# Reordering the first output projection's vector and tensor schedule, and sharing one set of PSUM banks between the Fourier phase and the second projection

A Trainium2 kernel in raw Bass, reviewed for correctness before it was run.

## The reference

~~~python
import jax, jax.numpy as jnp
from jax import lax
import numpy as np
D_MODEL = 1024
BATCH = 1
SEQ = 2048
DEPTH = 1
GRID_W = 64
NA_W = D_MODEL // 2
NA_HEAD_DIM = 64
NA_HEADS = NA_W // NA_HEAD_DIM
NA_KH = 8
NA_KW = 16
ML_W = D_MODEL // 2
ML_HEADS = 4
ML_HEAD_DIM = ML_W // ML_HEADS
MIX_W = NA_W + ML_W
ML_CHUNK = 64
CONV_W = 5
EPS = 1e-6
IN_SPLITS = (NA_W,) * 4 + (ML_W,) * 5 + (ML_HEADS,) * 4
IN_W = 4 * NA_W + 5 * ML_W + 4 * ML_HEADS
def rmsnorm(x, w):
    x32 = x.astype(jnp.float32)
    return x32 * lax.rsqrt(jnp.mean(x32 * x32, axis=-1, keepdims=True) + EPS) * w
def centred_short_conv(u, w, b):
    T = u.shape[1]
    pad = CONV_W // 2
    up = jnp.pad(u, ((0, 0), (pad, pad), (0, 0)))
    out = up[:, 0:T] * w[0]
    for j in range(1, CONV_W):
        out = out + up[:, j:j + T] * w[j]
    return out + b
def neighbourhood_attention(q, k, v, rpb):
    B, T, _ = q.shape
    rows = T // GRID_W
    kh = min(NA_KH, rows)
    def to_grid(t):
        return t.reshape(B, rows, GRID_W, NA_HEADS, NA_HEAD_DIM).transpose(0, 3, 1, 2, 4)
    qg = to_grid(q) * (NA_HEAD_DIM ** -0.5)
    kgrid, vgrid = to_grid(k), to_grid(v)
    r = jnp.arange(rows)
    row_idx = jnp.clip(r - kh // 2, 0, rows - kh)[:, None] + jnp.arange(kh)[None, :]
    kg = kgrid[:, :, row_idx]
    vg = vgrid[:, :, row_idx]
    col = jnp.arange(GRID_W)
    col_start = jnp.clip(col - NA_KW // 2, 0, GRID_W - NA_KW)
    col_mask = (col[None, :] >= col_start[:, None]) & (col[None, :] < col_start[:, None] + NA_KW)
    dy = row_idx - r[:, None] + NA_KH - 1
    dx = jnp.clip(col[None, :] - col[:, None], -(NA_KW - 1), NA_KW - 1) + NA_KW - 1
    bias = rpb[:, dy[:, None, :, None], dx[None, :, None, :]]
    s = jnp.einsum('bhrcd,bhrjkd->bhrcjk', qg, kg).astype(jnp.float32) + bias[None]
    s = jnp.where(col_mask[:, None, :], s, -jnp.inf)
    p = jax.nn.softmax(s.reshape(B, NA_HEADS, rows, GRID_W, kh * GRID_W), axis=-1).reshape(s.shape)
    o = jnp.einsum('bhrcjk,bhrjkd->bhrcd', p, vg)
    return o.transpose(0, 2, 3, 1, 4).reshape(B, T, NA_W)
def mlstm_chunkwise(q, k, v, i_pre, f_pre):
    B, H, T, d = q.shape
    L = ML_CHUNK
    nc = T // L
    q = q.reshape(B, H, nc, L, d)
    k = (k * (d ** -0.5)).reshape(B, H, nc, L, d)
    v = v.reshape(B, H, nc, L, d)
    i_pre = i_pre.reshape(B, H, nc, L)
    b = jnp.cumsum(jax.nn.log_sigmoid(f_pre).reshape(B, H, nc, L), axis=-1)
    b_last = b[..., -1]
    a = b_last[..., None] - b + i_pre
    def step(carry, inp):
        C, n, m = carry
        k_c, v_c, a_c, bl_c = inp
        m_new = jnp.maximum(bl_c + m, jnp.max(a_c, axis=-1))
        decay = jnp.exp(bl_c + m - m_new)
        w = jnp.exp(a_c - m_new[..., None])
        C_new = decay[..., None, None] * C + jnp.einsum('bhs,bhse,bhsd->bhed', w, v_c, k_c)
        n_new = decay[..., None] * n + jnp.einsum('bhs,bhsd->bhd', w, k_c)
        return (C_new, n_new, m_new), (C, n, m)
    init = (jnp.zeros((B, H, d, d), q.dtype), jnp.zeros((B, H, d), q.dtype), jnp.zeros((B, H), q.dtype))
    xs = (jnp.moveaxis(k, 2, 0), jnp.moveaxis(v, 2, 0), jnp.moveaxis(a, 2, 0), jnp.moveaxis(b_last, 2, 0))
    _, (C_prev, n_prev, m_prev) = lax.scan(step, init, xs)
    C_prev = jnp.moveaxis(C_prev, 0, 2)
    n_prev = jnp.moveaxis(n_prev, 0, 2)
    m_prev = jnp.moveaxis(m_prev, 0, 2)
    lower = jnp.tril(jnp.ones((L, L), dtype=bool))
    Dlog = jnp.where(lower, b[..., :, None] - b[..., None, :] + i_pre[..., None, :], -jnp.inf)
    m_inter = b + m_prev[..., None]
    m_t = jnp.maximum(m_inter, jnp.max(Dlog, axis=-1))
    S = jnp.einsum('bhntd,bhnsd->bhnts', q, k) * jnp.exp(Dlog - m_t[..., None])
    inter = jnp.exp(m_inter - m_t)
    num = jnp.einsum('bhnts,bhnse->bhnte', S, v) + inter[..., None] * jnp.einsum('bhned,bhntd->bhnte', C_prev, q)
    den = jnp.sum(S, axis=-1) + inter * jnp.einsum('bhnd,bhntd->bhnt', n_prev, q)
    h = num / jnp.maximum(jnp.abs(den), jnp.exp(-m_t))[..., None]
    return h.reshape(B, H, T, d)
def hybrid_mixer(h, w_in, b_in, conv_w, conv_b, rpb, ml_norm_w, w_out):
    B, T, _ = h.shape
    proj = h @ w_in + b_in
    split_idx = np.cumsum(IN_SPLITS)[:-1].tolist()
    (na_q, na_k, na_v, na_z, ml_q, ml_k, ml_v, ml_o, ml_z,
     i_f, f_f, i_b, f_b) = jnp.split(proj, split_idx, axis=-1)
    na_out = neighbourhood_attention(na_q, na_k, na_v, rpb) * jax.nn.silu(na_z)
    qk = jax.nn.silu(centred_short_conv(jnp.concatenate([ml_q, ml_k], axis=-1), conv_w, conv_b))
    mq, mk = jnp.split(qk, 2, axis=-1)
    def heads(t):
        return t.reshape(B, T, ML_HEADS, ML_HEAD_DIM).transpose(0, 2, 1, 3)
    mq, mk, mv = heads(mq), heads(mk), heads(ml_v)
    i_f, f_f, i_b, f_b = (g.transpose(0, 2, 1) for g in (i_f, f_f, i_b, f_b))
    h_fwd = mlstm_chunkwise(mq, mk, mv, i_f, f_f)
    flip = lambda t: jnp.flip(t, axis=2)
    h_bwd = flip(mlstm_chunkwise(flip(mq), flip(mk), flip(mv), flip(i_b), flip(f_b)))
    hm = (h_fwd + h_bwd).transpose(0, 2, 1, 3) * jax.nn.sigmoid(ml_o).reshape(B, T, ML_HEADS, ML_HEAD_DIM)
    mu = jnp.mean(hm, axis=-1, keepdims=True)
    var = jnp.mean(jnp.square(hm - mu), axis=-1, keepdims=True)
    hm = ((hm - mu) * lax.rsqrt(var + EPS)).reshape(B, T, ML_W) * ml_norm_w
    ml_out = hm * jax.nn.silu(ml_z)
    return jnp.concatenate([na_out, ml_out], axis=-1) @ w_out
def first_inputs(seed: int = 0) -> dict:
    key = jax.random.key(seed)
    ks = jax.random.split(key, 14)
    D = D_MODEL
    x = jax.random.normal(ks[0], (BATCH, SEQ, D), jnp.float32)
    c = jax.random.normal(ks[1], (BATCH, D), jnp.float32)
    w_ada = jax.random.normal(ks[2], (DEPTH, D, 3 * D), jnp.float32) * (0.5 * D ** -0.5)
    b_ada = jax.random.normal(ks[3], (DEPTH, 3 * D), jnp.float32) * 0.02
    norm_w = 1.0 + 0.1 * jax.random.normal(ks[4], (DEPTH, D), jnp.float32)
    w_in = jax.random.normal(ks[5], (DEPTH, D, IN_W), jnp.float32) * (D ** -0.5)
    n_main = 4 * NA_W + 5 * ML_W
    fgate_base = jnp.linspace(3.0, 6.0, ML_HEADS, dtype=jnp.float32)
    gk = jax.random.split(ks[6], 5)
    b_in = jnp.concatenate([
        0.02 * jax.random.normal(gk[0], (DEPTH, n_main), jnp.float32),
        0.1 * jax.random.normal(gk[1], (DEPTH, ML_HEADS), jnp.float32),
        fgate_base + 0.1 * jax.random.normal(gk[2], (DEPTH, ML_HEADS), jnp.float32),
        0.1 * jax.random.normal(gk[3], (DEPTH, ML_HEADS), jnp.float32),
        fgate_base + 0.1 * jax.random.normal(gk[4], (DEPTH, ML_HEADS), jnp.float32),
    ], axis=-1)
    conv_w = jax.random.normal(ks[7], (DEPTH, CONV_W, 2 * ML_W), jnp.float32) * (CONV_W ** -0.5)
    conv_b = 0.02 * jax.random.normal(ks[8], (DEPTH, 2 * ML_W), jnp.float32)
    rpb = 0.1 * jax.random.normal(ks[9], (DEPTH, NA_HEADS, 2 * NA_KH - 1, 2 * NA_KW - 1), jnp.float32)
    ml_norm_w = 1.0 + 0.1 * jax.random.normal(ks[10], (DEPTH, ML_W), jnp.float32)
    w_out = jax.random.normal(ks[11], (DEPTH, MIX_W, D), jnp.float32) * (MIX_W ** -0.5)
    final_norm_w = 1.0 + 0.1 * jax.random.normal(ks[12], (D,), jnp.float32)
    return {'x': x, 'c': c, 'w_ada': w_ada, 'b_ada': b_ada, 'norm_w': norm_w, 'w_in': w_in,
            'b_in': b_in, 'conv_w': conv_w, 'conv_b': conv_b, 'rpb': rpb, 'ml_norm_w': ml_norm_w,
            'w_out': w_out, 'final_norm_w': final_norm_w}
def first_block(x, c, w_ada, b_ada, norm_w, w_in, b_in, conv_w, conv_b, rpb, ml_norm_w, w_out, final_norm_w):
    h_res = x.astype(jnp.float32)
    c_act = jax.nn.silu(c.astype(jnp.float32))
    for l in range(DEPTH):
        mod = c_act @ w_ada[l] + b_ada[l]
        shift, scale, gate = jnp.split(mod, 3, axis=-1)
        h = rmsnorm(h_res, norm_w[l]) * (1.0 + scale[:, None, :]) + shift[:, None, :]
        y = hybrid_mixer(h, w_in[l], b_in[l], conv_w[l], conv_b[l], rpb[l], ml_norm_w[l], w_out[l])
        h_res = h_res + gate[:, None, :] * y
    return rmsnorm(h_res, final_norm_w).astype(x.dtype)
HEAD_DIM = 64
MIX_WIDTH = D_MODEL
FOURIER_WIDTH = MIX_WIDTH // 2
ATTN_WIDTH = MIX_WIDTH - FOURIER_WIDTH
N_FOURIER_GROUPS = FOURIER_WIDTH // HEAD_DIM
N_SLOTS = ATTN_WIDTH // HEAD_DIM
DILATED_CONFIGS = ((128, 1), (512, 4), (2048, 16))
N_CFG = len(DILATED_CONFIGS)
N_ATTN_HEADS = N_SLOTS * N_CFG
QKV_WIDTH = N_ATTN_HEADS * HEAD_DIM
IN_WIDTH = 2 * FOURIER_WIDTH + 3 * QKV_WIDTH + ATTN_WIDTH
SPLIT_POINTS = tuple(int(p) for p in np.cumsum([FOURIER_WIDTH, FOURIER_WIDTH, QKV_WIDTH, QKV_WIDTH, QKV_WIDTH]))
NORM_EPS = 1e-6
MASK_VALUE = -1e30
def alibi_slopes(n):
    return 2.0 ** (-8.0 * jnp.arange(1, n + 1, dtype=jnp.float32) / n)
def rms_norm(t, w):
    t32 = t.astype(jnp.float32)
    return t32 * lax.rsqrt(jnp.mean(t32 * t32, axis=-1, keepdims=True) + NORM_EPS) * w.astype(jnp.float32)
def dilated_window_attention(q, k, v, window, dilation, slopes):
    B, S, H, DH = q.shape
    radius = window // (2 * dilation)
    blk = radius
    L = S // dilation
    N = B * dilation
    nb = -(-L // blk)
    Lp = nb * blk
    def to_sub(t):
        return t.reshape(B, L, dilation, H, DH).transpose(0, 2, 1, 3, 4).reshape(N, L, H, DH)
    qs, ks, vs = to_sub(q), to_sub(k), to_sub(v)
    qb = jnp.pad(qs, ((0, 0), (0, Lp - L), (0, 0), (0, 0))).reshape(N, nb, blk, H, DH)
    pad_kv = ((0, 0), (blk, Lp - L + blk), (0, 0), (0, 0))
    kp = jnp.pad(ks, pad_kv).reshape(N, nb + 2, blk, H, DH)
    vp = jnp.pad(vs, pad_kv).reshape(N, nb + 2, blk, H, DH)
    kb = jnp.concatenate([kp[:, :-2], kp[:, 1:-1], kp[:, 2:]], axis=2)
    vb = jnp.concatenate([vp[:, :-2], vp[:, 1:-1], vp[:, 2:]], axis=2)
    scores = jnp.einsum('nbqhd,nbkhd->nbhqk', qb, kb)
    a = jnp.arange(blk)[:, None]
    c = jnp.arange(3 * blk)[None, :]
    rel = c - blk - a
    key_pos = jnp.arange(nb)[:, None, None] * blk - blk + c[None]
    valid = (jnp.abs(rel)[None] <= radius) & (key_pos >= 0) & (key_pos < L)
    dist = (jnp.abs(rel) * dilation).astype(jnp.float32)
    bias = -slopes[:, None, None] * dist[None]
    scores = jnp.where(valid[None, :, None], scores + bias[None, None], MASK_VALUE)
    m = jnp.max(scores, axis=-1, keepdims=True)
    p = jnp.exp(scores - m)
    s = jnp.sum(p, axis=-1, keepdims=True)
    o = jnp.einsum('nbhqk,nbkhd->nbqhd', p / s, vb)
    lse = (m + jnp.log(s))[..., 0].transpose(0, 1, 3, 2)
    o = o.reshape(N, Lp, H, DH)[:, :L].reshape(B, dilation, L, H, DH).transpose(0, 2, 1, 3, 4).reshape(B, S, H, DH)
    lse = lse.reshape(N, Lp, H)[:, :L].reshape(B, dilation, L, H).transpose(0, 2, 1, 3).reshape(B, S, H)
    return o, lse
def second_inputs(seed: int = 0) -> dict:
    key = jax.random.key(seed)
    ks = jax.random.split(key, 7)
    x = jax.random.normal(ks[0], (BATCH, SEQ, D_MODEL), jnp.float32)
    norm_w = 1.0 + 0.02 * jax.random.normal(ks[1], (D_MODEL,), jnp.float32)
    w_in = jax.random.normal(ks[2], (D_MODEL, IN_WIDTH), jnp.float32) * D_MODEL ** -0.5
    q_norm_w = 1.0 + 0.02 * jax.random.normal(ks[3], (N_ATTN_HEADS, HEAD_DIM), jnp.float32)
    k_norm_w = 1.0 + 0.02 * jax.random.normal(ks[4], (N_ATTN_HEADS, HEAD_DIM), jnp.float32)
    w_fourier = jax.random.normal(ks[5], (N_FOURIER_GROUPS, HEAD_DIM, HEAD_DIM), jnp.float32) * HEAD_DIM ** -0.5
    w_out = jax.random.normal(ks[6], (MIX_WIDTH, D_MODEL), jnp.float32) * MIX_WIDTH ** -0.5
    return {"x": x, "norm_w": norm_w, "w_in": w_in, "q_norm_w": q_norm_w,
            "k_norm_w": k_norm_w, "w_fourier": w_fourier, "w_out": w_out}
def second_block(x, norm_w, w_in, q_norm_w, k_norm_w, w_fourier, w_out):
    B, S, _ = x.shape
    slopes = alibi_slopes(N_SLOTS)
    h = x.astype(jnp.float32)
    for _layer in range(DEPTH):
        hn = rms_norm(h, norm_w)
        proj = hn @ w_in.astype(jnp.float32)
        u_f, g_f, q, k, v, g_a = jnp.split(proj, SPLIT_POINTS, axis=-1)
        u_f = u_f.reshape(B, S, N_FOURIER_GROUPS, HEAD_DIM)
        f = jnp.fft.fft2(u_f, axes=(1, 3), norm="ortho").real.astype(jnp.float32)
        f = jnp.einsum('bsgc,gcd->bsgd', f, w_fourier.astype(jnp.float32)).reshape(B, S, FOURIER_WIDTH)
        y_f = f * jax.nn.silu(g_f)
        q = rms_norm(q.reshape(B, S, N_ATTN_HEADS, HEAD_DIM), q_norm_w) * HEAD_DIM ** -0.5
        k = rms_norm(k.reshape(B, S, N_ATTN_HEADS, HEAD_DIM), k_norm_w)
        v = v.reshape(B, S, N_ATTN_HEADS, HEAD_DIM)
        outs, lses = [], []
        for c, (window, dilation) in enumerate(DILATED_CONFIGS):
            sl = slice(c * N_SLOTS, (c + 1) * N_SLOTS)
            o_c, lse_c = dilated_window_attention(q[:, :, sl], k[:, :, sl], v[:, :, sl], window, dilation, slopes)
            outs.append(o_c)
            lses.append(lse_c)
        alpha = jax.nn.softmax(jnp.stack(lses, axis=0), axis=0)
        o = jnp.sum(alpha[..., None] * jnp.stack(outs, axis=0), axis=0).reshape(B, S, ATTN_WIDTH)
        y_a = o * jax.nn.silu(g_a)
        mixed = jnp.concatenate([y_f, y_a], axis=-1) @ w_out.astype(jnp.float32)
        h = h + mixed
    return h.astype(x.dtype)
def setup_inputs(seed=0):
    out = dict(first_inputs(seed))
    for name, value in second_inputs(seed + 1).items():
        if name != "x":
            out[name + "_2"] = value
    return out
def reference(
    x, c, w_ada, b_ada, norm_w, w_in, b_in, conv_w, conv_b, rpb, ml_norm_w, w_out, final_norm_w,
    norm_w_2, w_in_2, q_norm_w_2, k_norm_w_2, w_fourier_2, w_out_2,
):
    x = first_block(
        x, c, w_ada, b_ada, norm_w, w_in, b_in, conv_w, conv_b, rpb, ml_norm_w, w_out,
        final_norm_w,
    )
    return second_block(
        x, norm_w_2, w_in_2, q_norm_w_2, k_norm_w_2, w_fourier_2, w_out_2,
    )
_drawn_inputs = setup_inputs
def setup_inputs(seed=0):
    import zlib
    import numpy as np
    out = dict(_drawn_inputs(seed))
    spreads = {}
    factors = {'b_ada': 3.652,
     'norm_w': 2.731,
     'conv_b': 8.0,
     'rpb': 8.0,
     'ml_norm_w': 3.635,
     'norm_w_2': 6.355,
     'q_norm_w_2': 8.0,
     'k_norm_w_2': 8.0}
    for name, (base, spread) in spreads.items():
        noise = np.random.default_rng([zlib.crc32(name.encode()), seed]).standard_normal(out[name].shape)
        drawn = base * np.exp(spread * noise) if base else spread * noise
        out[name] = __import__('jax').numpy.asarray(drawn.astype(out[name].dtype))
    for name, factor in factors.items():
        out[name] = (out[name] * factor).astype(out[name].dtype)
    return out
~~~

## The kernel before

This version read memory that it had not written, or went out of bounds:

~~~text
RuntimeError: Attempt to read data for psum tensor z1 (id: 48) accessed memory that's potentially conflicting with
  - f1 (line 41, 
~~~

Parts that the change does not touch are left out, as marked.

~~~python
from contextlib import ExitStack
import numpy as np
import concourse.bass as bass
from concourse import mybir
F32 = mybir.dt.float32
ALU = mybir.AluOpType
ACT = mybir.ActivationFunctionType
P = 128
T = 2048
D = 1024
KC = D // P
TB = 512
NTB = T // TB
NT = T // P
HALF = D // 2
EPS = 1e-6
BIG = 1e30
GRID_W = 64
ROWS = T // GRID_W
NA_KH = 8
NA_KW = 16
NDY = 2 * NA_KH - 1
NDX = 2 * NA_KW - 1
PAIRS = HALF // P
ML_HEADS = HALF // P
RPB_PAD = 64
NA_TR = 4
NA_TC = 16
NA_RG = ROWS // NA_TR
NA_CG = GRID_W // NA_TC
NA_WW = 32
NA_WIN = (0, 8, 24, 32)
NA_KEYS = 3 * NA_TR * NA_WW
DILATIONS = (1, 4, 16)
N_CFG = len(DILATIONS)
QKV = N_CFG * HALF
def open_memory(nc, ctx, sems=None):
    def sb(name, shape, dt=F32):
        return ctx.enter_context(nc.sbuf_tensor(name, shape, dt))
    def ps(name, shape):
        return ctx.enter_context(nc.psum_tensor(name, shape, F32))
    def sem(name):
        made = ctx.enter_context(nc.semaphore(name))
# ... lines 44 to 202 left out
def gate_rows(nc, t, hT, gates, decay):
    with ExitStack() as ctx:
# ... lines 205 to 243 left out
        with nc.Block() as block:
# ... lines 245 to 312 left out
            def _(dve):
# ... lines 314 to 339 left out
                for k in range(2 * NT // 4):
                    dve.wait_ge(turned, k + 1)
                    dr, c = divmod(4 * k, NT)
                    src = pq[:, k % 2].rearrange("p (c q h) -> p c q h", c=4, q=4)[:, :, :, 0:n]
                    nc.vector.tensor_copy(gates[:, c:c + 4, dr], src).then_inc(cols_out, 1)
                for dr in range(2):
                    dve.wait_ge(picked, dr + 1)
                    nc.vector.tensor_copy(decay[:, dr], pd[:, dr, 0:NT * n].rearrange("p (c h) -> p c h", h=n)).then_inc(d, 1)
        clear(nc, sems, sems[0])
def mlstm(nc, t, hT, mix, gates, decay):
    L = P + 1
    with ExitStack() as ctx:
        sems = []
        sb, ps, sem = open_memory(nc, ctx, sems)
        NW = 5
        K_, Q_, Z_, V_, O_ = range(NW)
# ... lines 356 to 442 left out
        with nc.Fori(0, ML_HEADS) as back:
            h = (ML_HEADS - 1) - back
            with nc.Block() as block:
# ... lines 446 to 484 left out
                def _(pe):
# ... lines 486 to 502 left out
                    NS = NT - 1
                    def turn(i):
                        if i >= 2:
                            need(pe, k_weighed, 2 * i - 2)
# ... lines 507 to 551 left out
                def _(act):
# ... lines 553 to 568 left out
                    NS = NT - 1
# ... lines 570 to 593 left out
                def _(dve):
# ... lines 595 to 616 left out
                    NS = NT - 1
# ... lines 618 to 685 left out
class GridTail:
# ... lines 687 to 721 left out
    def scale_last(self, nc, dve, mix, bank):
        g = PAIRS - 1
        for c in range(NA_CG):
            dst = self.o.rearrange("p (r c x) -> p c r x", c=NA_CG, x=NA_TC)[:, c]
            src = bank[4 + c][:, :].rearrange("p (r x) -> p r x", x=NA_TC)[:, :, ::-1]
            dve.wait_ge(self.inverse, c + 1)
            nc.vector.tensor_tensor(dst, dst, src, ALU.mult).then_inc(self.scaled, 1)
        dve.wait_ge(self.scaled, g + NA_CG)
        for cols in (slice(0, TB), slice(TB, T)):
            nc.vector.tensor_tensor(mix[:, g, cols], self.o[:, cols], mix[:, g, cols], ALU.mult).then_inc(self.mixed, 1)
def grid_attention(nc, t, hT, mix, shared, late):
    NCH = P // NA_WW // NA_TR * NA_CG
# ... lines 734 to 745 left out
    with ExitStack() as ctx:
        sems = []
        sb, ps, sem = open_memory(nc, ctx, sems)
        K_, V_, Q_, Z_ = range(4)
# ... lines 750 to 790 left out
        NU = NA_RG * NA_CG
        T_BANK = 4
        O_BANK = 7
# ... lines 794 to 797 left out
        with nc.Block() as block:
            @block.sync
            def _(sp):
# ... lines 801 to 810 left out
                def fetch_tables(g):
                    need(sp, biased, NU * g)
                    for h in range(2):
                        for c in range(NA_CG):
                            half = h if c % 2 == 0 else 1 - h
                            for i in range(NA_TR):
# ... lines 817 to 819 left out
                                rows = slice(half * h2 + i * NA_TC, half * h2 + (i + 1) * NA_TC)
                                sp.dma_start(inner[rows, c].rearrange("p (y k) -> p y k", k=NA_WW), src).then_inc(raw_in, 16)
                def store_inverse(g):
                    sp.wait_ge(t_out, g + 1)
                    for h in range(2):
                        row = t["na_inverse"][g, h].rearrange("(r i c x) -> c r i x", i=NA_TR, c=NA_CG, x=NA_TC)
                        for c in range(NA_CG):
                            half = h if c % 2 == 0 else 1 - h
                            src = inv_row[c:NU:NA_CG, half * h2:(half + 1) * h2].rearrange("r (i x) -> r i x", x=NA_TC)
                            sp.dma_start(row[c], src).then_inc(late.inv_stored, 16)
                fetch_tables(0)
                for h in range(ML_HEADS):
# ... lines 832 to 981 left out
            def _(act):
# ... lines 983 to 1002 left out
                for g in range(PAIRS + 1):
                    for n in range(16):
# ... lines 1005 to 1022 left out
                        elif s == Q_:
                            for r in range(2):
                                dst = q[:, NA_CG * (2 * tb + r):NA_CG * (2 * tb + r + 1)].rearrange("p c (i x) -> p i c x", x=NA_TC)[:, :, :, ::-1]
                                src = bank[tb][:, r * TB // 2:(r + 1) * TB // 2].rearrange("p (i c x) -> p i c x", c=NA_CG, x=NA_TC)
                                nc.scalar.activation(dst, src, ACT.Identity, bias=small[:, 0, g:g + 1], scale=-scale).then_inc(out_act, 1)
                        else:
                            src = bank[O_BANK if tb == 0 else T_BANK + tb - 1]
                            nc.scalar.activation(mix[:, g, b], src[:], ACT.Silu, bias=small[:, 3, g:g + 1]).then_inc(out_act, 1)
                    if g == PAIRS:
                        break
# ... lines 1033 to 1038 left out
            def _(dve):
# ... lines 1040 to 1056 left out
                def write_out(g, k):
                    dve.wait_ge(pv, NA_RG * g + k + 1)
                    dst = o[:, k * 4 * GRID_W:(k + 1) * 4 * GRID_W].rearrange("p (i c x) -> p i c x", c=NA_CG, x=NA_TC)
                    src = bank[O_BANK][:, 0:4 * GRID_W].rearrange("p (c i x) -> p i c x", i=NA_TR, x=NA_TC)[:, :, :, ::-1]
                    nc.vector.tensor_copy(dst, src).then_inc(out, 1)
                def invert(g):
                    dve.wait_ge(t_turned, g + 1)
# ... lines 1064 to 1093 left out
def project_first(nc, t, mix_na, shared, hT, late):
    x_src = t["x"][0].rearrange("(b p) d -> b p d", p=P)
    y_dst = t["x1"].rearrange("(b p) d -> b p d", p=P)
    ML = PAIRS
    h2 = P // 2
    with ExitStack() as ctx:
        sems = []
        sb, ps, sem = open_memory(nc, ctx, sems)
        NS = 4
        y = shared[:, 0:2].rearrange("p a (s d) -> p (a s) d", d=D)
# ... lines 1104 to 1109 left out
        gate_b = sb("a_gate", [P, D])
        m1, u = gate_b[:, 0:TB], gate_b[:, TB:D]
        nw = sb("a_nw", [P, KC])
        epst = sb("a_eps", [P, 1])
        st = sb("a_st", [P, NT, 6])
        ident = sb("a_ident", [P, P])
        bank = [ps(f"a{i}", [P, TB]) for i in range(8)]
        consts = sem("a_consts")
        gate_in = sem("a_gate_in")
# ... lines 1119 to 1125 left out
        plain = sem("a_plain")
        prod = sem("a_prod")
        prod7 = sem("a_prod7")
        shared_sums = sem("a_sums")
        ys = sem("a_ys")
        m1_out = sem("a_m1_out")
        held = sem("a_held")
        whole = sem("a_whole")
        joined = sem("a_joined")
        squared = sem("a_squared")
# ... lines 1136 to 1145 left out
        NJ = NT // 2
        CHUNKS = [0, 1, 2, 4, 5, 6, 7, 3]
        USED = {1: 1, 2: 2, 3: 4, 4: 5, 5: 6, 6: 7}
        def bank_of(j, i):
            return (7 * (j - 1) + i + 3) % 6
        def tile_done(eng, b):
            if b < 2:
                eng.wait_ge(ys, 2 * b + 2)
            elif b % 2 == 0:
                eng.wait_ge(held, 7 * (b // 2 - 1) + 6)
            else:
                eng.wait_ge(whole, b // 2)
                eng.wait_ge(joined, 3 * (b // 2))
        with nc.Block() as block:
            @block.sync
            def _(sp):
                def fetch(b):
                    if b >= NS:
# ... lines 1164 to 1166 left out
                        elif b % 2 == 0:
                            sp.wait_ge(prod, 7 * (j - 1) + 1)
                            sp.wait_ge(shared_sums, 4 * j)
                        else:
                            sp.wait_ge(prod, 7 * (j - 1) + 6)
                    sp.dma_start(stage[:, b % NS], t["mix_rows"][:, :, b * P:(b + 1) * P].rearrange("k p n -> p k n")).then_inc(fetched[b % NS], 16)
                def load(b):
# ... lines 1174 to 1195 left out
            def _(pool):
                def sum_tiles(j):
# ... lines 1198 to 1204 left out
                    if j >= 3:
                        pool.wait_ge(prod, 7 * (j - 3) + 5)
                    else:
                        pool.wait_ge(late.mixed, PAIRS + 1)
# ... lines 1209 to 1214 left out
                def join(j):
                    lo, hi = slice(0, TB), slice(TB, D)
                    a, c = y[:, (2 * j) % NS], y[:, (2 * j + 1) % NS]
                    h0 = 7 * (j - 1)
                    pool.wait_ge(held, h0 + 5)
                    nc.gpsimd.tensor_tensor(a[:, hi], a[:, hi], u, ALU.add).then_inc(joined, 1)
                    pool.wait_ge(x_in[(2 * j + 1) % NS], 16 * (2 * j // NS + 1))
                    pool.wait_ge(held, h0 + 7)
                    nc.gpsimd.tensor_tensor(c[:, lo], c[:, lo], u, ALU.add).then_inc(joined, 1)
                    nc.gpsimd.tensor_tensor(c[:, hi], c[:, hi], u, ALU.add).then_inc(joined, 1)
# ... lines 1225 to 1234 left out
                sum_tiles(1)
                for j in range(1, NJ):
                    if j + 1 < NJ:
                        sum_tiles(j + 1)
                    join(j)
            @block.tensor
            def _(pe):
                def turn(b):
                    pe.wait_ge(scaled, b + 1)
                    need(pe, out, 2 * b)
# ... lines 1245 to 1249 left out
                def product(j, i):
# ... lines 1251 to 1253 left out
                    s = lambda m: [sums[:, j % 2, m, k] for k in range(ML)]
                    done = 4 * (j - 1)
                    if i == 1:
                        lhs, rhs = ml(a), B11
# ... lines 1258 to 1263 left out
                    elif i == 3:
                        lhs, rhs = s(0), B12
                        pe.wait_ge(shared_sums, done + 1)
                        if j == 1:
                            pe.wait_ge(t1_out, 1)
                    elif i == 4:
                        lhs, rhs = s(1), T2
                        pe.wait_ge(shared_sums, done + 2)
                        if j == 1:
                            pe.wait_ge(made, 3)
                    elif i == 5:
                        lhs, rhs = s(2), B22
                        pe.wait_ge(shared_sums, done + 4)
                    elif i == 6:
                        lhs, rhs = ml(c), T3
                    else:
                        lhs, rhs = cols(c), T4
                    was = 7 * (j - 1) + i - 7
                    if was >= 0:
                        jj, ii = was // 7 + 1, was % 7 + 1
                        if ii == 7:
                            pe.wait_ge(whole, jj)
                        else:
                            pe.wait_ge(held, 7 * (jj - 1) + USED[ii])
                        if ii == 1:
                            pe.wait_ge(m1_out, jj)
                    for k in range(ML):
                        last = nc.tensor.matmul(bank[bank_of(j, i)][:], lhs[k], rhs[:, k], start=(k == 0), stop=(k == ML - 1))
                    last.then_inc(prod, 1)
                for c in range(NA_CG):
                    lhs = late.ones[:, c % 2]
                    nc.tensor.matmul(bank[4 + c][:], lhs, late.spread_rows(c), start=True, stop=True).then_inc(late.inverse, 1)
                for b in range(2):
                    pe.wait_ge(fetched[b], 16)
                for m, k in enumerate(CHUNKS):
                    pe.wait_ge(gated, m + 1)
                    if m == KC - 1:
                        pe.wait_ge(late.mixed, PAIRS)
                    for b in range(2):
                        for n in range(2):
                            rows = mix_na[:, k, b * P:(b + 1) * P] if k < ML else stage[:, b, k - ML]
                            last = nc.tensor.matmul(bank[2 * b + n][:], rows, w[:, k, n * TB:(n + 1) * TB], start=(m == 0), stop=(m == KC - 1))
                            if m == KC - 1:
                                last.then_inc(plain, 1)
                pe.wait_ge(late.mixed, PAIRS + 1)
                pe.wait_ge(consts, 32)
                for j in range(1, NJ):
                    product(j, 1)
                    product(j, 2)
                    turn(2 * j - 2)
                    product(j, 3)
                    product(j, 4)
                    turn(2 * j - 1)
                    product(j, 5)
                    product(j, 6)
                    product(j, 7)
                turn(NT - 2)
                turn(NT - 1)
            @block.scalar
            def _(act):
                act.wait_ge(once, 1)
                for b in range(NT):
                    h, s = b % 2, b % NS
                    if b % 2 == 0 and b > 0:
                        j = b // 2
                        act.wait_ge(prod, 7 * (j - 1) + 1)
                        act.wait_ge(gated, KC)
                        need(act, joined, 3 * (j - 1))
                        nc.scalar.copy(m1, bank[bank_of(j, 1)][:]).then_inc(m1_out, 1)
                    tile_done(act, b)
                    need(act, turned, 2 * (b - 1))
# ... lines 1335 to 1344 left out
            def _(dve):
                def put(b):
                    for n in range(2):
                        dve.wait_ge(turned, 2 * b + n + 1)
                        nc.vector.tensor_tensor(hT[:, 4 * n:4 * n + 4, b * P:(b + 1) * P], bank[6 + n][:, :].rearrange("p (k q) -> p k q", q=P),
                                                nw[:, 4 * n:4 * n + 4].unsqueeze(2).broadcast_to([P, 4, P]), ALU.mult).then_inc(out, 1)
                def add(j, what):
                    a, c = y[:, (2 * j) % NS], y[:, (2 * j + 1) % NS]
                    lo, hi = slice(0, TB), slice(TB, D)
                    h0 = 7 * (j - 1)
                    step, dst, other = {"c11 first": (1, a[:, lo], a[:, lo]), "c11": (2, a[:, lo], a[:, lo]), "c12 first": (3, a[:, hi], a[:, hi]), "c22 first": (3, c[:, hi], c[:, hi]),
                                        "u2": (4, u, m1), "c12": (5, a[:, hi], a[:, hi]), "u3": (6, u, u), "c21": (7, c[:, lo], c[:, lo])}[what]
                    if what == "c11 first":
                        dve.wait_ge(x_in[(2 * j) % NS], 16 * (2 * j // NS + 1))
                    elif what == "c11":
                        dve.wait_ge(held, h0 + 1)
                    elif what == "c22 first":
                        dve.wait_ge(x_in[(2 * j + 1) % NS], 16 * (2 * j // NS + 1))
                    elif what == "u2":
                        dve.wait_ge(m1_out, j)
                        need(dve, joined, 3 * (j - 1))
                    elif what in ("c12", "u3"):
                        dve.wait_ge(joined, 3 * (j - 1) + 1)
                    elif what == "c21":
                        dve.wait_ge(joined, 3 * (j - 1) + 2)
                    dve.wait_ge(prod, 7 * (j - 1) + step)
                    nc.vector.tensor_tensor(dst, bank[bank_of(j, step)][:], other, ALU.add).then_inc(whole if what == "c21" else held, 1)
                def norm(b):
                    dve.wait_ge(rooted, 2 * b + 1)
                    nc.vector.reciprocal(st[:, b, 2:3], st[:, b, 1:2]).then_inc(recip, 1)
                    dve.wait_ge(recip, 2 * b + 1)
                    rows = y[:, b % NS].rearrange("p (s d) -> p s d", s=2)
                    nc.vector.scalar_tensor_tensor(out=rows, in0=rows, scalar=st[:, b, 2:3], in1=fw_b[:], op0=ALU.mult, op1=ALU.mult).then_inc(normed, 1)
                def norm_again(b):
                    dve.wait_ge(rooted, 2 * b + 2)
                    nc.vector.reciprocal(st[:, b, 5:6], st[:, b, 4:5]).then_inc(recip, 1)
                nc.vector.memset(epst[:], EPS).then_inc(once, 1)
                late.scale_last(nc, dve, mix_na, bank)
                for b in range(2):
                    dve.wait_ge(x_in[b], 16)
                    for n in range(2):
                        cols = slice(n * TB, (n + 1) * TB)
                        dve.wait_ge(plain, 2 * b + n + 1)
                        nc.vector.tensor_tensor(y[:, b, cols], bank[2 * b + n][:], y[:, b, cols], ALU.add).then_inc(ys, 1)
                dve.wait_ge(made, 1)
                nc.vector.tensor_tensor(B12, B12, B11, ALU.subtract).then_inc(t1_out, 1)
                dve.wait_ge(consts, 32)
                dve.wait_ge(fw_in, 16)
                norm(0)
                for j in range(1, NJ):
                    if j > 1:
                        norm(2 * j - 2)
                    add(j, "c11 first")
                    norm_again(2 * j - 2)
                    if j > 1:
                        add(j - 1, "c21")
                    norm(2 * j - 1)
                    add(j, "c11")
                    put(2 * j - 2)
                    norm_again(2 * j - 1)
                    add(j, "c12 first")
                    add(j, "c22 first")
                    add(j, "u2")
                    put(2 * j - 1)
                    add(j, "c12")
                    add(j, "u3")
                norm(NT - 2)
                norm_again(NT - 2)
                add(NJ - 1, "c21")
                norm(NT - 1)
                put(NT - 2)
                norm_again(NT - 1)
                put(NT - 1)
        clear(nc, sems, sems[0])
def project_second(nc, t, mix_f, mix_att, hT, late, tail):
    x_src = t["x1"].rearrange("(b p) d -> b p d", p=P)
    y_dst = t["out"][0].rearrange("(b p) d -> b p d", p=P)
    NX = 6
    NJ = NT // 2
    with ExitStack() as ctx:
        sems = []
        sb, ps, sem = open_memory(nc, ctx, sems)
        more = sb("z_x", [P, NX - 2, D])
        y = [hT[:, 7].rearrange("p (s d) -> p s d", d=D)[:, s] for s in range(2)] + [more[:, s] for s in range(NX - 2)]
        sums = late.w[:, 0:3].rearrange("p a k q -> p (a k q)").rearrange("p (s m k q) -> p s m k q", s=2, m=3, q=P)
        m1 = sb("z_m1", [P, 4, TB])
        u = sb("z_u", [P, TB])
        bank = [ps(f"z{i}", [P, TB]) for i in range(8)]
        x_in = [sem(f"z_x_in{i}") for i in range(NX)]
        prod = sem("z_prod")
        summed = sem("z_sums")
        m1_out = sem("z_m1_out")
        begun = sem("z_begun")
        held = sem("z_held")
        joined = sem("z_joined")
        stored = [sem(f"z_stored{i}") for i in range(NX)]
        AHEAD = 3
        ORDER = [(j, 1) for j in range(AHEAD)]
        for j in range(NJ):
            ORDER += [(j, i) for i in range(2, 8)] + ([(j + AHEAD, 1)] if j + AHEAD < NJ else [])
        USED = {2: 1, 3: 3, 4: 4, 5: 5, 6: 6, 7: 7}
        def done(j, i):
            return ORDER.index((j, i)) + 1
        def bank_of(j, i):
            return (5 + ORDER.index((j, i))) % 8
        with nc.Block() as block:
            @block.sync
            def _(sp):
# ... lines 1453 to 1456 left out
                for b in range(NT):
                    if b % 2 == 0:
                        sp.wait_ge(held, 7 * (b // 2) + 5)
                    else:
                        sp.wait_ge(held, 7 * (b // 2) + 7)
                        sp.wait_ge(joined, 3 * (b // 2) + 3)
                    sp.dma_start(y_dst[b], y[b % NX]).then_inc(stored[b % NX], 16)
# ... lines 1464 to 1469 left out
            def _(pool):
                def sum_tiles(j):
# ... lines 1472 to 1476 left out
                    if j >= 2:
                        pool.wait_ge(prod, done(j - 2, 5))
                    nc.gpsimd.tensor_tensor(s1, a21, a22, ALU.add).then_inc(summed, 1)
                    pool.wait_ge(summed, n + 1)
# ... lines 1481 to 1484 left out
                def join(j):
                    lo, hi = slice(0, TB), slice(TB, D)
                    a, c = y[2 * j % NX], y[(2 * j + 1) % NX]
                    h0 = 7 * j
                    pool.wait_ge(held, h0 + 4)
                    nc.gpsimd.tensor_tensor(a[:, hi], a[:, hi], u[:], ALU.add).then_inc(joined, 1)
                    pool.wait_ge(x_in[(2 * j + 1) % NX], 16 * ((2 * j + 1) // NX + 1))
                    pool.wait_ge(held, h0 + 6)
                    nc.gpsimd.tensor_tensor(c[:, lo], c[:, lo], u[:], ALU.add).then_inc(joined, 1)
                    nc.gpsimd.tensor_tensor(c[:, hi], c[:, hi], u[:], ALU.add).then_inc(joined, 1)
                sum_tiles(0)
                for j in range(NJ):
                    if j + 1 < NJ:
                        sum_tiles(j + 1)
                    join(j)
            @block.tensor
            def _(pe):
                def product(j, i):
# ... lines 1503 to 1515 left out
                        pe.wait_ge(summed, n + 2)
                    elif i == 5:
                        lhs, rhs = s(2), tail.B22
                        pe.wait_ge(summed, n + 4)
                    elif i == 6:
                        lhs, rhs = cols(mix_att, 2 * j + 1), tail.T3
                    else:
                        lhs, rhs = cols(mix_f, 2 * j + 1), tail.T4
                    was = ORDER.index((j, i)) - 8
                    if was >= 0:
                        jj, ii = ORDER[was]
                        if ii == 1:
                            pe.wait_ge(begun, jj + 1)
                            pe.wait_ge(m1_out, jj + 1)
                        else:
                            pe.wait_ge(held, 7 * jj + USED[ii])
                    for k in range(PAIRS):
                        if i == 1 and j == 0:
                            pe.wait_ge(late.wo_in[PAIRS + k], 16)
                        last = nc.tensor.matmul(bank[bank_of(j, i)][:], lhs[k], rhs[:, k], start=(k == 0), stop=(k == PAIRS - 1))
                    last.then_inc(prod, 1)
                pe.wait_ge(late.mixed, NTB * PAIRS)
                for j, i in ORDER:
                    if (j, i) == (0, 2):
                        pe.wait_ge(tail.made, 4)
                    product(j, i)
            @block.scalar
            def _(act):
                tail.collect(nc, act, bank, PAIRS - 1)
                for j in range(NJ):
                    act.wait_ge(prod, done(j, 1))
                    need(act, held, 7 * (j - 4) + 4)
                    nc.scalar.copy(m1[:, j % 4], bank[bank_of(j, 1)][:]).then_inc(m1_out, 1)
            @block.vector
            def _(dve):
                def begin(j):
                    dst = y[2 * j % NX][:, 0:TB]
                    dve.wait_ge(prod, done(j, 1))
                    dve.wait_ge(x_in[2 * j % NX], 16 * (2 * j // NX + 1))
                    nc.vector.tensor_tensor(dst, bank[bank_of(j, 1)][:], dst, ALU.add).then_inc(begun, 1)
                def add(j, what):
                    a, c = y[2 * j % NX], y[(2 * j + 1) % NX]
                    lo, hi = slice(0, TB), slice(TB, D)
                    step, dst, other = {"c11": (2, a[:, lo], a[:, lo]), "c12 first": (3, a[:, hi], a[:, hi]), "c22 first": (3, c[:, hi], c[:, hi]),
                                        "u2": (4, u[:], m1[:, j % 4]), "c12": (5, a[:, hi], a[:, hi]), "u3": (6, u[:], u[:]), "c21": (7, c[:, lo], c[:, lo])}[what]
                    dve.wait_ge(prod, done(j, step))
                    if what == "c11":
                        dve.wait_ge(begun, j + 1)
                    elif what == "c22 first":
                        dve.wait_ge(x_in[(2 * j + 1) % NX], 16 * ((2 * j + 1) // NX + 1))
                    elif what == "u2":
                        dve.wait_ge(m1_out, j + 1)
                        need(dve, joined, 3 * j)
                    elif what in ("c12", "u3"):
                        dve.wait_ge(joined, 3 * j + 1)
                    elif what == "c21":
                        dve.wait_ge(joined, 3 * j + 2)
                    nc.vector.tensor_tensor(dst, bank[bank_of(j, step)][:], other, ALU.add).then_inc(held, 1)
                tail.join(nc, dve, bank, PAIRS - 1)
                tail.mix_blocks(nc, dve, mix_f)
                for j in range(AHEAD):
                    begin(j)
                for j in range(NJ):
                    add(j, "c11")
                    add(j, "c12 first")
# ... lines 1581 to 1583 left out
                    add(j, "u3")
                    add(j, "c21")
                    if j + AHEAD < NJ:
                        begin(j + AHEAD)
        clear(nc, sems, sems[0])
# ... lines 1589 to 1604 left out
class Combine:
    POOL_STEPS = 5
    def __init__(self, nc, ctx, sems):
        sb, ps, sem = open_memory(nc, ctx, sems)
        U = T // (P // 2)
        self.rows = sb("mix_f", [P, PAIRS, T])
# ... lines 1611 to 1646 left out
    def spread_rows(self, sp, t, g, alphas, tb):
        half = P // 2
        need(sp, self.weighed, NTB * g + tb - len(alphas) + 1)
        for h in range(2):
            src = t["alpha"][g, :, h, tb * TB:(tb + 1) * TB]
            sp.dma_start(alphas[tb % len(alphas)][h * half:(h + 1) * half], src.partition_broadcast(half)).then_inc(self.al_in[tb % 2], 16)
    def lower_dve(self, nc, dve, g):
        dve.wait_ge(self.st_in, 16 * 2 * N_CFG * (g + 1))
# ... lines 1655 to 1664 left out
    def combine_pool(self, nc, pool, mix, g, alphas):
        U = T // (P // 2)
# ... lines 1667 to 1690 left out
def dilated_attention(nc, t, hT, mix, late):
    half = P // 2
    U = T // half
    BU = 4
    NB = U // BU
    NA = PAIRS * N_CFG
# ... lines 1697 to 1713 left out
    with ExitStack() as ctx:
        sems = []
        sb, ps, sem = open_memory(nc, ctx, sems)
        K_, Q_, V_, G_ = range(4)
        w = late.w
# ... lines 1719 to 1734 left out
        total = sb("total6", [P, N_CFG, U])
        bank = [ps(f"d{i}", [P, TB]) for i in range(8)]
        T_BANK, S_BANK, O_BANK = 4, 6, 7
        consts = sem("d_consts")
# ... lines 1739 to 1771 left out
        with nc.Block() as block:
            @block.sync
            def _(sp):
# ... lines 1775 to 1786 left out
                def store_stats(a):
                    g, c = divmod(a, N_CFG)
                    sp.wait_ge(exped, U * (a + 1))
                    for n, what in enumerate((negmax, total)):
                        dst = t["stats"][g, n, c].rearrange("h (b e q r) -> h e q r b", e=2, q=half, r=DILATIONS[c])
                        src = what[:, c].rearrange("p (r b e) -> p e r b", e=2, r=DILATIONS[c])
                        for h in range(2):
                            for e in range(2):
                                rows = slice(half, P) if (h + e) % 2 else slice(0, half)
                                sp.dma_start(dst[h, e], src[rows, e], allow_slow_non_contiguous=True).then_inc(late.st_stored, 16)
                for a in range(NA):
                    g, c = divmod(a, N_CFG)
# ... lines 1799 to 1825 left out
            def _(pe):
# ... lines 1827 to 1874 left out
                def values(a, k):
# ... lines 1876 to 1891 left out
                    last.then_inc(pv, 1)
                def tail(a, step):
                    if a < 0:
                        return
                    if step == 0:
                        turns(a, NB - 2)
                        values(a, NB - 3)
                    elif step == 1:
                        turns(a, NB - 1)
                        values(a, NB - 2)
                    elif step == 2:
                        values(a, NB - 1)
                pe.wait_ge(consts, 64)
                pe.wait_ge(once, 3)
                for a in range(NA):
# ... lines 1907 to 1935 left out
                    for k in range(NB - 2):
                        scores(a, k + 2)
                        turns(a, k)
                        if k > 0:
                            values(a, k - 1)
                for step in range(3):
                    tail(NA - 1, step)
            @block.scalar
            def _(act):
# ... lines 1945 to 2011 left out
            def _(dve):
# ... lines 2013 to 2031 left out
                def write_out(a, k):
# ... lines 2033 to 2037 left out
                    res, j = divmod(BU * k * half, T // dil)
                    dst, src = by_residue(o[:, c], dil), bank[O_BANK][:, 0:BU * half]
                    if dil <= 4:
                        dst = dst[:, res, j:j + BU * half]
                    else:
                        dst, src = dst[:, res:res + 2], src.rearrange("p (r j) -> p r j", r=2)
                    nc.vector.tensor_copy(dst, src).then_inc(out, 1)
                def tail(a, step):
                    if a < 0:
                        return
                    if step < 2:
                        copies(a, NB - 2 + step)
                    write_out(a, NB - 3 + step)
                dve.wait_ge(once, 3)
                for a in range(NA):
# ... lines 2053 to 2091 left out
                tail(NA - 1, 1)
                tail(NA - 1, 2)
        clear(nc, sems, sems[0])
class FourierTail:
    def __init__(self, nc, ctx, hT, sems):
        sb, ps, sem = open_memory(nc, ctx, sems)
        M = T // 2
        self.u = sb("u5", [P, T])
        self.ue = sb("ue5", [P, 2, M])
        self.s = self.ue[:, :, :].rearrange("p i n -> p (i n)").rearrange("p (s n) -> p s n", n=M // 2)
        self.qs = sb("qs5", [P, 2, M // 2])
        self.mid_out = sb("mid_out5", [P, 1])
        self.done = sem("f_done")
        self.qs_out = sem("f_qs_out")
        self.joined = sem("f_joined")
        self.mixed = sem("f_mixed")
        self.made = sem("f_made")
        self.wo = hT[:, 0:4].rearrange("p a n -> p (a n)").rearrange("p (k n) -> p k n", n=D)
        more = hT[:, 4:7].rearrange("p a (k n) -> p a k n", n=TB)
        self.B21, self.B22 = self.wo[:, 0:PAIRS, 0:TB], self.wo[:, 0:PAIRS, TB:D]
        self.B11, self.T1 = self.wo[:, PAIRS:KC, 0:TB], self.wo[:, PAIRS:KC, TB:D]
        self.T3, self.T2, self.T4 = (more[:, i] for i in range(3))
    def make(self, nc, pool, late):
        for k in range(KC):
            pool.wait_ge(late.wo_in[k], 16)
# ... lines 2117 to 2122 left out
    def collect(self, nc, act, bank, g):
        act.wait_ge(self.done, g + 1)
        need(act, self.joined, 12 * g)
        for i in range(2):
            nc.scalar.copy(self.qs[:, i], bank[2 * i + 1][:]).then_inc(self.qs_out, 1)
        nc.scalar.copy(self.mid_out[:], bank[4][:, 0:1]).then_inc(self.qs_out, 1)
    def join(self, nc, dve, bank, g):
        M = T // 2
        H = M // 2
# ... lines 2132 to 2151 left out
def fourier(nc, t, hT, mix, mix_att, late, tail):
    M = T // 2
    MC = M // P
    H = M // 2
    KH = MC // 2
    NTR = 3
    last_pair = PAIRS - 1
    with ExitStack() as ctx:
        sems = []
        sb, ps, sem = open_memory(nc, ctx, sems)
        U_, G_ = range(2)
        w = late.w
        u, ue = tail.u, tail.ue
        trig = sb("trig5", [P, NTR, 4, H])
        chan = sb("chan5", [P, 2, P])
        wd = sb("wd5", [P, P])
        ab = sb("ab5", [P, 2, P])
        co = sb("co5", [P, 2, MC, P])
        mid = sb("mid5", [1, P])
        alt_row = w[0:1, 2].rearrange("p k n -> p (k n)")[:, 0:H]
        alt_col = sb("alt_col", [P, 1])
        one = sb("one5", [1, 1])
        bank = [ps(f"f{i}", [P, TB]) for i in range(8)]
        consts = sem("f_consts")
        once = sem("f_once")
        w_in = [sem(f"f_w{i}") for i in range(2)]
        wd_in = sem("f_wd_in")
        trig_in = [sem(f"f_trig{i}") for i in range(NTR)]
        proj = sem("f_proj")
        out_act = sem("f_out_act")
        ab_done = sem("f_ab_done")
        ab_out = sem("f_ab_out")
        folded = sem("f_folded")
        zeroed = sem("f_zeroed")
        coef = sem("f_coef")
        co_out = sem("f_co_out")
        trig_used = sem("f_trig_used")
        done, qs_out, joined, mixed = tail.done, tail.qs_out, tail.joined, tail.mixed
        w_v = t["w_in_2"].rearrange("(k p) n -> p k n", p=P)
        wo = hT[:, 0:4].rearrange("p a n -> p (a n)").rearrange("p (k n) -> p k n", n=D)
        half = P // 2
        U_BANK = [5, 6, 7, 4]
        with nc.Block() as block:
# ... lines 2195 to 2238 left out
            def _(pe):
                for g in range(PAIRS):
# ... lines 2241 to 2279 left out
                    for k in range(KH):
# ... lines 2281 to 2287 left out
                        x = nc.tensor.matmul(bank[4][:, 0:1], co[:, 0, k], alt_col[:], start=False, stop=(k == KH - 1))
                    x.then_inc(done, 1)
            @block.scalar
            def _(act):
                late.combine_act(nc, act, last_pair)
                for g in range(PAIRS):
# ... lines 2294 to 2311 left out
                    for i in range(2):
                        act.wait_ge(coef, 3 * g + i + 1)
                        need(act, done, g)
                        for n in range(2):
                            nc.scalar.copy(co[:, i, 4 * n:4 * n + 4], bank[4 + 2 * i + n][:, :].rearrange("p (m c) -> p m c", c=P)).then_inc(co_out, 1)
# ... lines 2317 to 2337 left out
def shape_constants():
# ... lines 2339 to 2361 left out
    M = T // 2
# ... lines 2363 to 2405 left out
INPUTS = ["x", "c", "w_ada", "b_ada", "norm_w", "w_in", "b_in", "conv_w", "conv_b", "rpb", "ml_norm_w", "w_out", "final_norm_w",
          "norm_w_2", "w_in_2", "q_norm_w_2", "k_norm_w_2", "w_fourier_2", "w_out_2"]
SCRATCH = {
# ... lines 2409 to 2417 left out
def kernel(**inputs):
# ... lines 2419 to 2422 left out
    t = {name: nc.dram_tensor("in_" + name, a.shape, F32, kind="ExternalInput").ap() for name, a in arrays.items()}
    t |= {name: nc.dram_tensor(name, shape, F32, kind="Internal").ap() for name, shape in SCRATCH.items()}
    t["out"] = nc.dram_tensor("out_0", (1, T, D), F32, kind="ExternalOutput").ap()
# ... lines 2426 to 2429 left out
~~~

## The change

The last Fourier pair is drained inside `project_second`, so the eight PSUM banks now belong to `FourierTail`, and both phases use the same tensors. In both seven-product projections the scalar engine becomes the only PSUM reader of product 1, and the vector engine adds the SBUF copy `m1` instead. The vector program of `project_first` is rearranged so that the norms of a tile pair finish within that pair's own trip. The transposes move earlier between the products to match.

~~~diff
--- before.py
+++ after.py
@@ -1284,10 +1284,8 @@
                         if ii == 7:
                             pe.wait_ge(whole, jj)
                         else:
                             pe.wait_ge(held, 7 * (jj - 1) + USED[ii])
-                        if ii == 1:
-                            pe.wait_ge(m1_out, jj)
                     for k in range(ML):
                         last = nc.tensor.matmul(bank[bank_of(j, i)][:], lhs[k], rhs[:, k], start=(k == 0), stop=(k == ML - 1))
                     last.then_inc(prod, 1)
                 for c in range(NA_CG):
@@ -1308,13 +1306,13 @@
                 pe.wait_ge(late.mixed, PAIRS + 1)
                 pe.wait_ge(consts, 32)
                 for j in range(1, NJ):
                     product(j, 1)
+                    turn(2 * j - 2)
                     product(j, 2)
-                    turn(2 * j - 2)
                     product(j, 3)
+                    turn(2 * j - 1)
                     product(j, 4)
-                    turn(2 * j - 1)
                     product(j, 5)
                     product(j, 6)
                     product(j, 7)
                 turn(NT - 2)
@@ -1355,21 +1353,22 @@
                     step, dst, other = {"c11 first": (1, a[:, lo], a[:, lo]), "c11": (2, a[:, lo], a[:, lo]), "c12 first": (3, a[:, hi], a[:, hi]), "c22 first": (3, c[:, hi], c[:, hi]),
                                         "u2": (4, u, m1), "c12": (5, a[:, hi], a[:, hi]), "u3": (6, u, u), "c21": (7, c[:, lo], c[:, lo])}[what]
                     if what == "c11 first":
                         dve.wait_ge(x_in[(2 * j) % NS], 16 * (2 * j // NS + 1))
+                        dve.wait_ge(m1_out, j)
                     elif what == "c11":
                         dve.wait_ge(held, h0 + 1)
                     elif what == "c22 first":
                         dve.wait_ge(x_in[(2 * j + 1) % NS], 16 * (2 * j // NS + 1))
                     elif what == "u2":
-                        dve.wait_ge(m1_out, j)
                         need(dve, joined, 3 * (j - 1))
                     elif what in ("c12", "u3"):
                         dve.wait_ge(joined, 3 * (j - 1) + 1)
                     elif what == "c21":
                         dve.wait_ge(joined, 3 * (j - 1) + 2)
                     dve.wait_ge(prod, 7 * (j - 1) + step)
-                    nc.vector.tensor_tensor(dst, bank[bank_of(j, step)][:], other, ALU.add).then_inc(whole if what == "c21" else held, 1)
+                    src = m1 if step == 1 else bank[bank_of(j, step)][:]
+                    nc.vector.tensor_tensor(dst, src, other, ALU.add).then_inc(whole if what == "c21" else held, 1)
                 def norm(b):
                     dve.wait_ge(rooted, 2 * b + 1)
                     nc.vector.reciprocal(st[:, b, 2:3], st[:, b, 1:2]).then_inc(recip, 1)
                     dve.wait_ge(recip, 2 * b + 1)
@@ -1390,31 +1389,27 @@
                 nc.vector.tensor_tensor(B12, B12, B11, ALU.subtract).then_inc(t1_out, 1)
                 dve.wait_ge(consts, 32)
                 dve.wait_ge(fw_in, 16)
                 norm(0)
+                norm_again(0)
+                norm(1)
+                put(0)
+                norm_again(1)
                 for j in range(1, NJ):
-                    if j > 1:
-                        norm(2 * j - 2)
                     add(j, "c11 first")
-                    norm_again(2 * j - 2)
-                    if j > 1:
-                        add(j - 1, "c21")
-                    norm(2 * j - 1)
                     add(j, "c11")
-                    put(2 * j - 2)
-                    norm_again(2 * j - 1)
                     add(j, "c12 first")
                     add(j, "c22 first")
+                    put(2 * j - 1)
                     add(j, "u2")
-                    put(2 * j - 1)
                     add(j, "c12")
+                    norm(2 * j)
                     add(j, "u3")
-                norm(NT - 2)
-                norm_again(NT - 2)
-                add(NJ - 1, "c21")
-                norm(NT - 1)
-                put(NT - 2)
-                norm_again(NT - 1)
+                    norm_again(2 * j)
+                    add(j, "c21")
+                    norm(2 * j + 1)
+                    put(2 * j)
+                    norm_again(2 * j + 1)
                 put(NT - 1)
         clear(nc, sems, sems[0])
 def project_second(nc, t, mix_f, mix_att, hT, late, tail):
     x_src = t["x1"].rearrange("(b p) d -> b p d", p=P)
@@ -1428,9 +1423,9 @@
         y = [hT[:, 7].rearrange("p (s d) -> p s d", d=D)[:, s] for s in range(2)] + [more[:, s] for s in range(NX - 2)]
         sums = late.w[:, 0:3].rearrange("p a k q -> p (a k q)").rearrange("p (s m k q) -> p s m k q", s=2, m=3, q=P)
         m1 = sb("z_m1", [P, 4, TB])
         u = sb("z_u", [P, TB])
-        bank = [ps(f"z{i}", [P, TB]) for i in range(8)]
+        bank = tail.bank
         x_in = [sem(f"z_x_in{i}") for i in range(NX)]
         prod = sem("z_prod")
         summed = sem("z_sums")
         m1_out = sem("z_m1_out")
@@ -1524,9 +1519,8 @@
                     was = ORDER.index((j, i)) - 8
                     if was >= 0:
                         jj, ii = ORDER[was]
                         if ii == 1:
-                            pe.wait_ge(begun, jj + 1)
                             pe.wait_ge(m1_out, jj + 1)
                         else:
                             pe.wait_ge(held, 7 * jj + USED[ii])
                     for k in range(PAIRS):
@@ -1549,11 +1543,11 @@
             @block.vector
             def _(dve):
                 def begin(j):
                     dst = y[2 * j % NX][:, 0:TB]
-                    dve.wait_ge(prod, done(j, 1))
+                    dve.wait_ge(m1_out, j + 1)
                     dve.wait_ge(x_in[2 * j % NX], 16 * (2 * j // NX + 1))
-                    nc.vector.tensor_tensor(dst, bank[bank_of(j, 1)][:], dst, ALU.add).then_inc(begun, 1)
+                    nc.vector.tensor_tensor(dst, m1[:, j % 4], dst, ALU.add).then_inc(begun, 1)
                 def add(j, what):
                     a, c = y[2 * j % NX], y[(2 * j + 1) % NX]
                     lo, hi = slice(0, TB), slice(TB, D)
                     step, dst, other = {"c11": (2, a[:, lo], a[:, lo]), "c12 first": (3, a[:, hi], a[:, hi]), "c22 first": (3, c[:, hi], c[:, hi]),
@@ -1563,9 +1557,8 @@
                         dve.wait_ge(begun, j + 1)
                     elif what == "c22 first":
                         dve.wait_ge(x_in[(2 * j + 1) % NX], 16 * ((2 * j + 1) // NX + 1))
                     elif what == "u2":
-                        dve.wait_ge(m1_out, j + 1)
                         need(dve, joined, 3 * j)
                     elif what in ("c12", "u3"):
                         dve.wait_ge(joined, 3 * j + 1)
                     elif what == "c21":
@@ -2100,8 +2093,9 @@
         self.ue = sb("ue5", [P, 2, M])
         self.s = self.ue[:, :, :].rearrange("p i n -> p (i n)").rearrange("p (s n) -> p s n", n=M // 2)
         self.qs = sb("qs5", [P, 2, M // 2])
         self.mid_out = sb("mid_out5", [P, 1])
+        self.bank = [ps(f"f{i}", [P, TB]) for i in range(8)]
         self.done = sem("f_done")
         self.qs_out = sem("f_qs_out")
         self.joined = sem("f_joined")
         self.mixed = sem("f_mixed")
@@ -2170,9 +2164,9 @@
         mid = sb("mid5", [1, P])
         alt_row = w[0:1, 2].rearrange("p k n -> p (k n)")[:, 0:H]
         alt_col = sb("alt_col", [P, 1])
         one = sb("one5", [1, 1])
-        bank = [ps(f"f{i}", [P, TB]) for i in range(8)]
+        bank = tail.bank
         consts = sem("f_consts")
         once = sem("f_once")
         w_in = [sem(f"f_w{i}") for i in range(2)]
         wd_in = sem("f_wd_in")
~~~

## The check

The check is the build for the chip, then a run in the instruction-level simulator with its race detector on. The run must end, and the outputs must be finite and agree with the reference within bounds. The ways it can end:

A. it passes
B. a data race: two accesses to the same memory (SBUF, PSUM or DRAM) that nothing orders, a PSUM bank conflict among them
C. a semaphore race: a wait that different increments can meet, or an increment or clear that is not ordered with a wait and can change what the wait sees
D. deadlock or hang: instructions wait on each other for ever, whether the build finds the cycle, the simulator stops, or the run times out
E. NaN or inf turns up in an output or on the way
F. wrong values: finite, but they differ from the reference by more than the check allows
G. a read of memory that was never written or still holds another tile's data, or an access out of bounds
H. the build refuses the kernel: no space, an operand or instruction that the hardware rules do not allow, or a check of the builder such as low-precision accumulation
I. the chip stops the program with an error

## The review, before the run

**Shared banks.** The old fault was `tail.collect` reading `z1` while the data belonged to `f1`. Both phases now take `bank = tail.bank`, so the read names the tensor that was written. `collect` still waits `self.done, g + 1`, which PE raises after the last matmul of the pair.

Products (0,1), (1,1) and (2,1) use banks 5, 6 and 7. The visible late reads in `collect` are of banks 1, 3 and 4. Products (0,2) to (0,6) use banks 0 to 4. They need `mix_f`, which `mix_blocks` finishes after `tail.join`. The wait itself is in left-out lines.

**PSUM space.** Eight [128, 512] fp32 banks fill the 16 KiB per partition. `FourierTail` must therefore be built after `dilated_attention` has released `d0..d7`. The constructor call is not shown. Its SBUF buffers (`u5`, `ue5`, `qs5`, about 20 KiB) also make a late construction likely. This is the place that deserves the least trust.

**`project_first`, bank reuse.** Product n = 7(j-1)+i-1 uses bank (n+4)%6, and `was` is n-6.
- Product (j,7) reuses the bank of (j,1) and waits `held` ≥ 7(j-1)+1. That increment is "c11 first", which now waits `m1_out` ≥ j. The dropped PE wait is therefore implied.
- Product (j,1) waits for (j-1,2), and (j,2) waits for `held` +4, past both readers of product 3.
- Product (j,6) waits `whole` ≥ j-1, which "c21" raised in the trip before.
- Banks 4 to 7 are freed by `late.mixed` ≥ PAIRS+1, and banks 0 to 3 by `t1_out`.

**`m1` and `u`.** ACT overwrites `m1` only after `joined` ≥ 3(j-1). The third join waits `held` h0+7, after both "c11 first" and "u2" of the previous trip. "u2" lost its own `m1_out` wait, but "c11 first" took it earlier on the same engine. `u` is still protected by `joined`.

**Deadlock, `project_first`.** "c11 first"(j) needs `m1_out` j. ACT reaches that copy only after scaling tile 2j-1, so it needs `recip` 4j. `norm_again(2j-1)` now runs at the end of trip j-1, or before the loop when j=1.
- `put(2j-2)` at that point needs `turn(2j-2)`, which sits behind product(j,1) alone. That turn needs `scaled` 2j-1 and `out` 4j-4, both met in trip j-1.
- `put(2j-1)` needs `turn(2j-1)` after product 3. That turn needs `scaled` 2j and `out` 4j-2, both met.
- `norm(2j)` needs ACT past `held` 7(j-1)+6, which "c12" just raised, and `turned` 4j-2, from `turn(2j-2)`.
- `norm(2j+1)` follows "c21" and needs `joined` 3j. Pool reaches it after "u3".
- At the end, `turn(14)` needs `out` 28 and `turn(15)` needs `out` 30. `put(13)` and `put(14)` supply them.

`recip` stays in the order 2b+1, 2b+2 for every b. The norms only moved earlier against the adds, so SP's stores and loads see looser order than before.

**`project_second`.** `begin(j)` waits `m1_out` j+1 and reads `m1[:, j % 4]`. ACT refills that slot after `held` ≥ 7(j-4)+4, which is "u2" of j-4 and comes after `begin(j-4)`. `begun` is still raised and "c11" still waits for it. PE reuse of a product 1 bank needs only `m1_out`, since ACT is its one reader. For example, (0,7) at index 8 waits `m1_out` 1, and (3,1) at index 9 waits `m1_out` 2. `begin(3)` needs `prod` 10, which does not depend on any later vector step.

**Other points.** The [128, 512] fp32 shapes match and the arithmetic is unchanged. The changed semaphores `held`, `m1_out`, `joined`, `whole` and `begun` each have one incrementing engine. Taking the second reader off product 1's bank also removes simultaneous ACT and DVE reads, which the Trainium skill's PSUM page lists as a collision.

The remaining doubt is in code not shown: the constructor's position, and the `project_second` path behind the previous stop.

Chances: A 0.70, B 0.08, C 0.03, D 0.06, E 0.01, F 0.04, G 0.02, H 0.05, I 0.01.

Forecast: A.

## The result

The version passed the check. It also gave the right result on a Trainium2 chip.

## Why

**Last Fourier pair across two phases.** The earlier run decides this place. It stopped on a read of `z1` whose bytes belonged to `f1`.

`tail.collect(nc, act, bank, PAIRS - 1)` runs inside `project_second` but drains what the Fourier matmuls left in PSUM. Both phases now say `bank = tail.bank`, so writer and reader use one set of tensors, and `act.wait_ge(self.done, g + 1)` follows the pair's last matmul. The first three products use banks 5, 6 and 7, by `(5 + ORDER.index((j, i))) % 8`. `collect` reads banks 1, 3 and 4, so those products miss its data.

Eight [128, 512] fp32 tensors fill PSUM. Had `FourierTail` been built while `d0` to `d7` were open, there would have been no space for them (not run). The constructor call is not printed; the pass shows that its place works.

**`m1` in `project_first`.** "c11 first" now reads SBUF. The wait on `prod` proves only that PE finished, so `dve.wait_ge(m1_out, j)` had to move there from "u2". Left in "u2", "c11 first" could have read `m1` before the scalar copy (not run).

"u2" comes later on the same engine and is covered by the earlier wait. ACT overwrites `m1` after `need(act, joined, 3 * (j - 1))`. The third join of the trip before follows `held` at h0 + 7, past both readers.

**Dropped tensor wait.** Product (j,7) reuses the bank of (j,1), since `was` is n - 6. It waits for `held` at 7(j-1) + 1, which is "c11 first", and that step already waited for `m1_out` at j. In `project_second`, ACT is the only reader of a product 1 bank, so `pe.wait_ge(m1_out, jj + 1)` is enough there.

**Order of norms.** In DVE code order, `norm_again(2j - 1)` now stands at the end of trip j-1, or before the loop for j = 1, ahead of `add(j, "c11 first")`. In ACT code order, the copy for j stands at the head of iteration b = 2j, after iteration 2j - 1.

Had `norm_again(2j - 1)` stayed after `add(j, "c11")`, DVE would wait at "c11 first" for `m1_out`. ACT, still in iteration 2j - 1, would wait for the reciprocal that DVE gives only later. That is a deadlock if the left-out ACT lines scale tile b in iteration b, as the `rooted` and `recip` counts suggest (not run).

**Transposes.** `put(2 * j)` at the end of DVE trip j needs `turn(2j)`, which stands after product (j+1,1) on PE, or after the loop for the last trip. That product waits for `held` at 7(j-1) + 2, met early in trip j. Had the turn stood after product (j+1,7), PE would wait for "c11 first" of trip j+1, which follows `put(2 * j)` on DVE: a cycle (not run).

**`m1` in `project_second`.** Slot `j % 4` is refilled after `held` at 7(j-4) + 4, "u2" of j-4. `begin(j - 4)` stands earlier on DVE, so both readers are past.

**Not settled.** The earlier stop concerns only the banks; no run separates the shared banks from the rescheduling. The order that keeps products (0,2) to (0,6) off banks still being drained rests partly on left-out lines.

## On a chip

The Trainium skill's PSUM page says that two engines reading one bank and quadrant at once collide on hardware. In the earlier `project_second`, ACT's copy and DVE's `begin` both followed the same `prod` count, and no printed wait orders one after the other. In the earlier `project_first` the copy for j > 1 did come after "c11 first": ACT's `tile_done` of tile 2j-1 waits for `whole` at j-1, which DVE raised after that read. The earlier run stopped at `z1`, which `collect` reads ahead of ACT's copies in `project_second`, so it does not show what the simulator says of such reads. Here the chip run gave the right result; that the new code has one PSUM reader for product 1 rests on the code.

## The review in hindsight

The forecast was right. Two steps decided it. The first was that "Both phases now take `bank = tail.bank`, so the read names the tensor that was written", which answers the earlier stop directly. The second was the trace of "c11 first", which found that it needs ACT past tile 2j-1 and that `norm_again(2j-1)` now stands ahead of it.

One step was looser than it reads. "ACT reaches that copy only after scaling tile 2j-1, so it needs `recip` 4j" is stated as fact, though the scaling lines are left out. The counts in `norm` and `norm_again` support it without printing it.

The remark that "SP's stores and loads see looser order than before" names no semaphore and closes nothing. The 8 percent for a data race was fair, given the hidden path from the drain of the last pair to products (0,2) to (0,6).

## What to carry to other kernels

When work is deferred into the next phase, the PSUM tensors it reads must be the same tensors the earlier phase wrote, held by an object that outlives both; the same bytes under a new name were refused here. When a reader switches from a PSUM bank to an SBUF copy, check that it waits for the copy's semaphore, since the producer's does not cover the copy. Then look at every bank wait that the new order makes redundant. Moving a wait earlier on an engine calls for tracing again what the engine it waits for needs from later steps.
